# A change to a kernel

A Trainium2 kernel in Tile. Each change is traced through the code before it is run; then its result is given, and at the end why.

## The inputs

From the reference program:

~~~python
D_MODEL = 1024
BATCH = 1
SEQ = 1024
DEPTH = 1
GRID_W = 64
HEAD_DIM_A = 128
N_Q_HEADS_A = 8
N_KV_HEADS_A = 2
ROPE_THETA = 10000.0
Q_BLOCK = 128
HEAD_DIM_B = 64
N_HEADS_PER_DIL = 4
DIL_PAIRS = ((128, 1), (512, 4), (2048, 16))
N_HEADS_B = N_HEADS_PER_DIL * len(DIL_PAIRS)
BAND_BLOCK = 64
N_REL_BUCKETS = 32
REL_MAX_DIST = 1024
D_FF = 4 * D_MODEL
D_PLE = 256
NORM_EPS = 1e-6
NEG_INF = -1e30
SPLIT_SIZES = (
    N_Q_HEADS_A * HEAD_DIM_A,
    N_KV_HEADS_A * HEAD_DIM_A,
    N_KV_HEADS_A * HEAD_DIM_A,
    N_HEADS_B * HEAD_DIM_B,
    N_HEADS_B * HEAD_DIM_B,
    N_HEADS_B * HEAD_DIM_B,
    D_MODEL,
    D_MODEL,
)
D_IN_PROJ = sum(SPLIT_SIZES)
kernel_name = "hybrid_gqa_axialrope_dilated_swa_sqrelu_ple"
_drawn_inputs = setup_inputs
def setup_inputs(seed: int = 0) -> dict:
    key = jax.random.key(seed)
    ks = jax.random.split(key, 20)
    f32 = jnp.float32
    def w(k, shape, fan_in):
        return jax.random.normal(k, shape, f32) * (fan_in ** -0.5)
    def gain(k, shape):
        return 1.0 + 0.05 * jax.random.normal(k, shape, f32)
    return {
        "x": jax.random.normal(ks[0], (BATCH, SEQ, D_MODEL), f32),
        "p": jax.random.normal(ks[1], (DEPTH, BATCH, SEQ, D_PLE), f32),
        "norm_mix_g": gain(ks[2], (DEPTH, D_MODEL)),
        "w_in": w(ks[3], (DEPTH, D_MODEL, D_IN_PROJ), D_MODEL),
        "b_gate": 0.02 * jax.random.normal(ks[4], (DEPTH, 2 * D_MODEL), f32),
        "q_norm_g": gain(ks[5], (DEPTH, HEAD_DIM_A)),
        "k_norm_g": gain(ks[6], (DEPTH, HEAD_DIM_A)),
        "rel_bias": 0.5 * jax.random.normal(ks[7], (N_REL_BUCKETS, N_HEADS_B), f32),
        "w_out_a": w(ks[8], (DEPTH, N_Q_HEADS_A * HEAD_DIM_A, D_MODEL), N_Q_HEADS_A * HEAD_DIM_A),
        "w_out_b": w(ks[9], (DEPTH, N_HEADS_PER_DIL * HEAD_DIM_B, D_MODEL), N_HEADS_PER_DIL * HEAD_DIM_B),
        "w_out": w(ks[10], (DEPTH, D_MODEL, D_MODEL), D_MODEL),
        "norm_mlp_g": gain(ks[11], (DEPTH, D_MODEL)),
        "w_ff1": w(ks[12], (DEPTH, D_MODEL, D_FF), D_MODEL),
        "w_ff2": w(ks[13], (DEPTH, D_FF, D_MODEL), D_FF),
        "norm_ple_g": gain(ks[14], (DEPTH, D_MODEL)),
        "w_ple_gate": w(ks[15], (DEPTH, D_MODEL, D_MODEL), D_MODEL),
        "w_ple": w(ks[16], (DEPTH, D_PLE, D_MODEL), D_PLE),
        "final_norm_g": gain(ks[17], (D_MODEL,)),
    }
def setup_inputs(seed=0):
    import zlib
    import numpy as np
    out = dict(_drawn_inputs(seed))
    spreads = {}
    factors = {'norm_mix_g': 8.0,
     'b_gate': 8.0,
     'q_norm_g': 8.0,
     'k_norm_g': 8.0,
     'norm_ple_g': 200.0,
     'norm_mlp_g': 6.028,
     'p': 3.615,
     'w_ple_gate': 5.135,
     'w_ple': 3.623}
    for name, (base, spread) in spreads.items():
        noise = np.random.default_rng([zlib.crc32(name.encode()), seed]).standard_normal(out[name].shape)
        drawn = base * np.exp(spread * noise) if base else spread * noise
        out[name] = __import__('jax').numpy.asarray(drawn.astype(out[name].dtype))
    for name, factor in factors.items():
        out[name] = (out[name] * factor).astype(out[name].dtype)
    return out
~~~

## The kernel

This version passes the check below. Parts that the changes do not touch are left out, as marked.

~~~python
import math
from contextlib import ExitStack
import numpy as np
import concourse.bass as bass
import concourse.tile as tile
from concourse import mybir
from concourse.masks import make_identity
F32 = mybir.dt.float32
F32R = mybir.dt.float32r
I32 = mybir.dt.int32
AF = mybir.ActivationFunctionType
ALU = mybir.AluOpType
AX = mybir.AxisListType
P = 128
S = 1024
D = 1024
NT = S // P
KD = D // P
GRID_W = 64
HA, HKV, DA = 8, 2, 128
# ... lines 21 to 24 left out
FF = 4096
DPLE = 256
EPS = 1e-6
# ... lines 28 to 31 left out
C_QA, C_KA, C_VA = 0, 1024, 1280
C_QB, C_KB, C_VB = 1536, 2304, 3072
C_GA = 3840
# ... lines 35 to 40 stand in the diff
    n = np.abs(rel)
    max_exact = nb // 2
    large = max_exact + (np.log(np.maximum(n, 1) / max_exact)
                         / math.log(REL_MAX_DIST / max_exact)
                         * (nb - max_exact)).astype(np.int32)
    large = np.minimum(large, nb - 1)
    return ret + np.where(n < max_exact, n, large).astype(np.int32)
def shape_constants():
    inv = np.power(np.float32(ROPE_THETA), -np.arange(0, 64, 2, dtype=np.float32) / np.float32(64))
    tok = np.arange(S)
    cos = np.zeros((S, 2, 2, 32), np.float32)
    sin = np.zeros((S, 2, 2, 32), np.float32)
    for half, pos in enumerate((tok // GRID_W, tok % GRID_W)):
# ... lines 54 to 64 left out
class Ring:
    def __init__(self, slots):
        self.slots, self.i = list(slots), 0
    def next(self):
        s = self.slots[self.i % len(self.slots)]
        self.i += 1
        return s
class Region:
    def __init__(self, tc, name, dtype, side, space=None):
        kw = {"space": space} if space is not None else {"side": side}
        self.pool = tc.alloc_tile_pool(name=name, bufs=1, **kw)
        self.name, self.dtype, self.n = name, dtype, 0
    def take(self, n):
        self.n += 1
        t = self.pool.tile([P, n], self.dtype, name=f"{self.name}{self.n}")
        return t[:, :]
    def ring(self, k, n):
        return Ring([self.take(n) for _ in range(k)])
    def close(self):
        self.pool.release()
def v3(ap, k):
    return ap.rearrange("p (k c) -> p k c", k=k)
class Winograd:
    SIDE = {1: "a11", 2: "a12", 3: "s4", 4: "a22", 5: "s1", 6: "s2", 7: "s3"}
    def __init__(self, layer, units, ps, outs, sums, operand, a22_units=1):
        self.l, self.nc, self.a22_units = layer, layer.nc, a22_units
        self.units, self.ps, self.outs, self.sums, self.operand = units, ps, outs, sums, operand
    def half(self, n):
# ... lines 93 to 95 left out
        return tuple(v3(self.units.next(), 8) for _ in range(2))
# ... lines 97 to 101 left out
        for i, src in enumerate((x, y)):
            self.l.split(*self.cut(o, i), src)
        return self.cut(o, 0), self.cut(o, 1)
    def early(self, j, w):
        raw = v3(self.l.raw2.next(), KD)
# ... lines 107 to 114 left out
        own = self.half(1024)
# ... lines 116 to 124 left out
        ps = self.ps.next()
# ... lines 126 to 128 left out
    def pair(self, j, ops, finish, dil=1):
        return Pair(self, j, ops, finish, dil)
    def run(self, jobs, cur=None):
        jobs = list(jobs)
        for i, (j, w, finish, dil) in enumerate(jobs):
            if cur is None:
                cur = self.early(j, w)
            p = self.pair(j, cur[2], finish, dil)
            if i == 0:
                self.late(*cur)
            p.mm(1, 2)
            cur = self.early(*jobs[i + 1][:2]) if i + 1 < len(jobs) else None
            p.mm(6, 5)
            p.first()
            if cur:
                self.late(*cur)
            p.mm(7, 3, 4)
            p.second()
class Pair:
    def __init__(self, wino, j, ops, finish, dil):
        self.w, self.nc, self.j, self.o, self.p, self.finish, self.dil = wino, wino.nc, j, ops, {}, finish, dil
# ... lines 150 to 156 left out
    def add(self, out, a, i, op=ALU.add):
# ... lines 158 to 170 left out
class Layer:
    def __init__(self, tc, io, scratch):
        self.tc, self.nc, self.io, self.dr = tc, tc.nc, io, scratch
    def load(self, out, in_):
        self.nc.sync.dma_start(out, in_)
    def split(self, hi, lo, src, eng=None):
        self.nc.scalar.activation(hi, src, AF.Copy)
        (eng or self.nc.vector).tensor_tensor(out=lo, in0=src, in1=hi.bitcast(F32), op=ALU.subtract)
# ... lines 179 to 187 left out
    def rsqrt(self, y, x, t):
        v = self.nc.vector
        v.tensor_scalar(y.bitcast(I32), x.bitcast(I32), 1, None, op0=ALU.logical_shift_right)
        v.tensor_scalar(y.bitcast(I32), y.bitcast(I32), -1, 0x5F3759DF, op0=ALU.mult, op1=ALU.add)
        for _ in range(3):
            v.tensor_tensor(out=t, in0=y, in1=y, op=ALU.mult)
            v.scalar_tensor_tensor(t, t, -0.5, x, op0=ALU.mult, op1=ALU.mult)
            v.scalar_tensor_tensor(y, t, 1.5, y, op0=ALU.add, op1=ALU.mult)
    def row_rstd(self, x, junk):
        sm = self.small.next()
        ss, xe, y, t = (sm[:, i:i + 1] for i in range(4))
# ... lines 199 to 202 left out
    def norm_tile(self, x, gain, xs, ps, hi, lo, junk=None):
        nc = self.nc
        r = self.row_rstd(x, xs if junk is None else junk)
        nc.vector.scalar_tensor_tensor(xs, x, r, gain, op0=ALU.mult, op1=ALU.mult)
# ... lines 207 to 210 left out
        self.load(out, bass.AP(tensor=g.tensor, offset=g.offset, ap=[[0, P], [1, g.shape[0]]]))
    def w_chunk(self, w, c0, ring, kd=KD, cols=P):
        raw = v3(self.raw.next(), kd)
        self.load(raw, w[:, c0:c0 + cols].rearrange("(k p) c -> p k c", p=P))
        hi, lo = v3(ring.next(), kd), v3(ring.next(), kd)
        self.split(hi, lo, raw)
        return hi, lo
    def w_rows(self, w, r0, c0, cols, ring, eng=None):
        n = 1024 // cols
        raw = v3(self.raw.next(), n)
        self.load(raw, w[r0 * P:(r0 + n) * P, c0:c0 + cols].rearrange("(k p) c -> p k c", p=P))
        hi, lo = v3(ring.next(), n), v3(ring.next(), n)
# ... lines 223 to 229 left out
    def run(self):
        tc, nc, io = self.tc, self.nc, self.io
        base = Region(tc, "base", F32, "left")
        self.ident = base.take(128)
# ... lines 234 to 236 left out
        self.rq = base.take(64)
        self.qss = base.take(64)
        self.qtmp = base.take(64)
        raw = base.take(4096)
        self.raw = Ring([raw[:, 1024 * i:1024 * i + 1024] for i in range(4)])
        self.raw2 = Ring([raw[:, 2048 * i:2048 * i + 2048] for i in range(2)])
        self.gain = base.ring(1, 1024)
        self.g_ring = Ring([base.take(1024), self.gain.slots[0]])
        pad = Region(tc, "pad", F32, "right")
        pad.take(8)
        psum = Region(tc, "psum", F32, None, space=bass.MemoryType.PSUM)
        self.psum = psum.take(4096)
# ... lines 249 to 255 stand in the diff
        pad.close()
        psum.close()
        base.close()
    def mix_inputs(self):
        tc, nc, io = self.tc, self.nc, self.io
        rh = Region(tc, "rh", F32R, "right")
        hT = [v3(rh.take(8192), KD) for _ in range(2)]
        wt = rh.ring(N_WT, 1024)
        w_in = io["w_in"][0]
        ps_v, ps_t = Ring(self.bank[:4]), Ring(self.bank2[2:])
        fw = Region(tc, "fw", F32, "left")
        fx = fw.take(5 * 1024)
        slots = [fx[:, 1024 * i:1024 * i + 1024] for i in range(5)]
# ... lines 269 to 278 left out
        def weights_b(i):
            wb.extend(self.w_rows(w_in, 4 * i, C_VB + 512, 256, w_ring))
        def v_mm(y, w):
            ps = ps_v.next()[:, :512 if w is wa else 256]
            sl = slice(y * P, (y + 1) * P)
# ... lines 284 to 286 left out
        def v_out(ps, y, w):
            sl = slice(y * P, (y + 1) * P)
            n = 512 if w is wa else 256
            st = vst.next()[:, :n]
# ... lines 291 to 312 left out
        xs, rs = {}, {}
        def fetch(t):
            xs[t] = x_ring.next()
            self.load(xs[t], io["x"][0, t * P:(t + 1) * P, :])
        def rstd(ts):
            sm = self.small.next()
            ss, xe, y, tt = (sm[:, 2 * i:2 * i + 2] for i in range(4))
# ... lines 320 to 326 left out
        def norm(t):
            sl = slice(t * P, (t + 1) * P)
# ... lines 329 to 334 left out
        def differences(t):
            f0, f1 = xs[t], xs[t + 4]
            b11, b21, b12, b22 = (y[:, o:o + 512] for y in (f0, f1) for o in (0, 512))
            sl = slice(t * P, (t + 1) * P)
# ... lines 339 to 388 left out
        own = [slots[4]]
# ... lines 390 to 396 left out
        wv.close()
        fz = Region(tc, "fz", F32, "left")
        own.append(fz.take(1024))
        wi.run(jobs, cur)
        fz.close()
        ht.close()
# ... lines 403 to 417 stand in the diff
        self.s_ring, self.pt_ring = fb.ring(6, 512), fb.ring(6, 512)
        def gate_half(c, h):
            if h == 0:
                self.gw = self.w_chunk(w_in, C_GA + c * P, wt)
                self.gst = self.g_ring.next()
            w, st, ps = self.gw, self.gst, self.bank[h if c == 2 * N_GW else 0]
            hs = slice(h * 512, h * 512 + 512)
            for k in range(KD):
                self.mm3([ps], (w[0][:, k, :], w[1][:, k, :]), [(hT[0][:, k, hs], hT[1][:, k, hs])],
                         k == 0, k == KD - 1)
# ... lines 428 to 436 left out
        def operands(g, pair):
            qT, kT, vv = q_ring.next(), k_ring.next(), v_ring.next()
            self.load_qk(g, pair, qT, kT)
# ... lines 440 to 442 left out
            return qT, kT, v3(vv, 9)
        steps = [(g, pair, m) for g in range(3) for pair in range(2) for m in range(4 if g < 2 else 2)]
        got = {(0, 0): operands(0, 0)}
        fill = gates()
# ... lines 447 to 453 stand in the diff
                if step:
                    g, pair, m = step
                    if m == 0 and (g, pair) != (2, 1):
# ... lines 457 to 465 left out
                sc_ = new if step else None
                if n in (9, 17, 21):
                    self.store_nd((9, 17, 21).index(n))
# ... lines 469 to 491 stand in the diff
        tab = tmp[0:64, 3 * NOFF:3 * NOFF + P]
        nc.vector.memset(tab, 0.0)
        nc.gpsimd.dma_start(hot, io["bucket_hot"].rearrange("p (g n) -> p g n", g=3))
        nc.gpsimd.dma_start(tab[0:N_REL_BUCKETS, 0:12], io["rel_bias"])
        nc.vector.memset(tab[32:33, 0:12], -BIG)
        for g in range(3):
            pb = ps.next()[:, :NOFF]
            nc.tensor.matmul(pb, lhsT=tab, rhs=hot[:, g, :], start=True, stop=True)
            o = st[:, NOFF * (g % 2):NOFF * (g % 2) + NOFF]
            nc.vector.tensor_scalar(o, pb, -1.0, None, op0=ALU.mult)
# ... lines 502 to 529 left out
    def load_v(self, g, pair, vv):
        nc = self.nc
        src = self.dr["vb"][g][:, pair * P:(pair + 1) * P]
# ... lines 533 to 551 left out
    def scores_b(self, step, qT, kT, vv):
# ... lines 553 to 556 left out
        ps = self.ps_sc.next()
        for j, (i, w0, _) in enumerate(tiles):
# ... lines 559 to 563 left out
        for j, (i, _, _) in enumerate(tiles):
            lo = 64 if g == 0 and i == 0 else 0
            hi = 192 if g == 0 and i == NT - 1 else nk
# ... lines 567 to 579 left out
    def turn_b(self, step, p, vv):
        nc = self.nc
        pts = []
        for hh in range(2):
            pp, pt = self.ps_pt.next(), self.pt_ring.next()
# ... lines 585 to 595 left out
        for j, (_, _, vt) in enumerate(tiles):
# ... lines 597 to 620 left out
    def weights_b(self, mix):
# ... lines 622 to 628 left out
        mx, z, tt = (mix[:, 288 + 32 * i:320 + 32 * i].rearrange("p (t h) -> p t h", t=NT) for i in range(3))
# ... lines 630 to 634 left out
        v.tensor_tensor(out=z, in0=e[:, 0], in1=den[:, 0], op=ALU.mult)
        for g in (1, 2):
            v.tensor_tensor(out=tt, in0=e[:, g], in1=den[:, g], op=ALU.mult)
            v.tensor_tensor(out=z, in0=z, in1=tt, op=ALU.add)
        v.reciprocal(z, z)
        for g in range(3):
            v.tensor_tensor(out=e[:, g], in0=e[:, g], in1=z, op=ALU.mult)
        pw = self.ps_w[0:96, 0:P]
        nc.tensor.transpose(pw, w, self.ident)
# ... lines 644 to 653 stand in the diff
                for hh in range(2):
                    self.load(w[64 * hh:64 * hh + 64, :],
                              bass.AP(tensor=wd.tensor, offset=wd.offset + (HG * g + 2 * pair + hh) * S,
                                      ap=[[0, 64], [1, S]]))
                v.tensor_tensor(out=u, in0=u, in1=w, op=ALU.mult)
                if g:
                    v.tensor_tensor(out=acc, in0=acc, in1=u, op=ALU.add)
# ... lines 661 to 667 stand in the diff
        self.gain_row(own, g)
# ... lines 669 to 677 stand in the diff
        ph = v3(ps, n)
        v.tensor_tensor(out=v3(t1[:, :w], n), in0=ph, in1=cos.unsqueeze(1).to_broadcast([P, n, DA]), op=ALU.mult)
        for part in range(2):
            o, i = part * 32, (1 - part) * 32
            for hf in range(2):
                a, b = hf * 64 + o, hf * 64 + i
# ... lines 684 to 711 stand in the diff
                self.rope(ps[:, :n * P], n, tc_[:, t, :], ts_[:, t, :], t1, t2)
                if blk == 0:
                    xe, y, tt = sm[:, 2:4], sm[:, 4:6], sm[:, 6:8]
                    nc.vector.tensor_scalar(xe, sm[:, 0:2], 1.0 / DA, EPS, op0=ALU.mult, op1=ALU.add)
                    self.rsqrt(y, xe, tt)
# ... lines 717 to 736 stand in the diff
        self.oA = [v3(self.ro.take(8192), HA) for _ in range(2)]
# ... lines 738 to 758 stand in the diff
            ps = s_ps.next()
            self.mm3([ps[:, 0:512], ps[:, 512:1024]], (q[0][:, sl], q[1][:, sl]),
                     [tuple(self.kT[i][:, kv, c * 512:(c + 1) * 512] for i in range(2)) for c in range(2)],
# ... lines 762 to 768 stand in the diff
            return p
        def weights(u, probs, kc, o):
            pp = t_ps.next()
            for j in range(4):
                nc.tensor.transpose(pp[:, j * P:(j + 1) * P], probs[j][:, kc * P:(kc + 1) * P], self.ident)
            pt = pt_ring.next()
            pt = (pt[:, 0:512], pt[:, 512:1024])
            self.split(pt[0], pt[1], pp)
            return u, pt, kc, o
        def values(u, pt, kc, o):
            kv = u // 2 // (HA // HKV)
            self.mm3([o], tuple(self.vA[i][:, kc, kv * P:(kv + 1) * P] for i in range(2)), [pt],
                     kc == 0, kc == NT - 1)
        def finish(u, o):
            h, half = divmod(u, 2)
            ou, rb = ou_ring.next(), rb_ring.next()
            nc.scalar.activation(ou, o, AF.Copy)
            rden = dens[u][:, 4:8]
            nc.vector.reciprocal(rden, dens[u][:, 0:4])
            for j in range(4):
                self.load(self.dr["rd"][u, j], rden[:, j:j + 1])
            rd = self.dr["rd"][u]
            self.load(rb, bass.AP(tensor=rd.tensor, offset=rd.offset, ap=[[0, P], [1, 512]]))
            nc.vector.tensor_tensor(out=ou, in0=ou, in1=rb, op=ALU.mult)
            hs = slice(half * 512, half * 512 + 512)
            self.split(self.oA[0][:, h, hs], self.oA[1][:, h, hs], ou)
# ... lines 795 to 797 left out
        def flush():
            while late:
                args = late.pop(0)
                values(*args)
                if args[2] == NT - 1:
                    finish(args[0], args[3])
        for u in range(nu + 1):
            nxt = []
            if u < nu:
                dens[u] = den_ring.next()
# ... lines 808 to 813 stand in the diff
                    new = [weights(u - 1, probs, kc, o) for kc in (2 * j, 2 * j + 1)]
                    flush()
                    late += new
            probs = nxt
# ... lines 818 to 824 stand in the diff
            ob = self.raw.next()
            self.load(ob, self.dr["ob"][pair])
            self.split(self.oB[0][:, pair, :], self.oB[1][:, pair, :], ob)
    def mix_outputs(self):
        tc, nc, io = self.tc, self.nc, self.io
        rm, rwt, wo0 = (Region(tc, n, d, "left") for n, d in (("m", F32), ("rwt", F32R), ("wo", F32R)))
        self.left = [rm, rwt, wo0]
        m = v3(rm.take(8192), KD)
        wt = rwt.ring(8, 1024)
        wo = [(wo0.take(1024), wo0.take(1024)) for _ in range(4)]
# ... lines 835 to 837 left out
        for c in range(KD):
            wa = self.w_chunk(io["w_out_a"][0], c * P, wt)
            raw = v3(self.raw.next()[:, :256], 2)
# ... lines 841 to 855 left out
            nc.vector.tensor_tensor(out=ga, in0=ga, in1=ya, op=ALU.mult)
            nc.vector.tensor_tensor(out=gb, in0=gb, in1=yb, op=ALU.mult)
            nc.vector.tensor_tensor(out=m[:, c, :], in0=ga, in1=gb, op=ALU.add)
        fg.close()
        self.ro.close()
        self.rc = Region(tc, "rc", F32R, "right")
# ... lines 862 to 868 stand in the diff
        gm = self.gain.next()
        self.gain_row(gm, io["norm_mlp_g"][0])
        for k in range(KD):
            if k >= 4:
                s = self.wc.next()
                wo.append((s[:, :1024], s[:, 1024:]))
            raw = self.raw.next()
            self.load(raw, io["w_out"][0][k * P:(k + 1) * P, :])
            self.split(wo[k][0], wo[k][1], raw)
        ps_m, ps_t = Ring(self.bank2[:2]), Ring(self.bank2[2:])
        def scale(t, x, xs):
            r = self.row_rstd(x, xs)
            nc.vector.scalar_tensor_tensor(xs, x, r, gm, op0=ALU.mult, op1=ALU.mult)
        def turn(t, xs):
            sl = slice(t % 4 * P, t % 4 * P + P)
            ps = ps_t.next()
            for k in range(KD):
                nc.tensor.transpose(ps[:, k * P:(k + 1) * P], xs[:, k * P:(k + 1) * P], self.ident)
            for i in range(2):
                nc.scalar.activation(hf[2 * i + t // 4][:, :, sl], v3(ps[:, 512 * i:512 * i + 512], 4), AF.Copy)
        for t in range(NT):
            sl = slice(t * P, (t + 1) * P)
            x, xs = x_ring.next(), x_ring.next()
# ... lines 892 to 908 left out
        for region in self.left[::-1]:
            region.close()
    def up(self):
        tc, nc, io = self.tc, self.nc, self.io
        w1 = io["w_ff1"][0]
        left = []
        def pair_tile(name, n):
            region = Region(tc, name, F32R, "left")
            left.append(region)
            return [tuple(v3(region.take(2048), 4) for _ in range(2)) for _ in range(n)]
        b11, b21 = pair_tile("ha", 2)
        b22, t1 = pair_tile("hb", 2)
        t2, t3, t4 = pair_tile("hc", 3)
        f11, f12, f21, f22 = (v3(a, 4) for a in self.hf)
        tiles = [a[:, o:o + 1024] for a in (self.hf[i] for i in (0, 3, 1, 2)) for o in (0, 1024)]
        s_hf, s_own = tiles[6:], [self.g_ring.slots[0], self.rs]
        def presplit():
# ... lines 926 to 932 stand in the diff
                    self.load(raw, src[:, o:o + 512])
                    self.split(hi, raw.bitcast(F32R), raw)
                    yield
                    for i, a in enumerate((hi.bitcast(F32), raw)):
                        self.load(self.dr[name][k, i, :, o:o + 512], a)
        pre = presplit()
        def relu2(j, i, u):
# ... lines 940 to 954 stand in the diff
        n_pair = FF // 256
        wi = Winograd(self, Ring([x[:, o:o + 1024] for x in self.wc.slots for o in (0, 1024)]), Ring(self.bank),
                      Ring(tiles[:6]), lambda j: s_hf if j and j % 2 == 0 else s_own,
                      {1: b11, 2: b21, 3: b22, 4: t4, 5: t1, 6: t2, 7: t3}, a22_units=2)
        self.split(*b11, f11)
        self.split(*b21, f21)
# ... lines 961 to 963 left out
        self.split(*t1, f11)
        x1 = wi.early(*job(1)[:2])
# ... lines 966 to 972 left out
        a, b = wi.pair(0, x0[2], relu2), wi.pair(1, x1[2], relu2)
# ... lines 974 to 978 left out
        wi.late(*x1)
        a.mm(7, 3, 4)
        a.second()
        cur = wi.early(*job(2)[:2])
        b.mm(7, 3, 4)
        b.second()
        wi.run([job(j) for j in range(2, n_pair)], cur)
        for region in left[::-1]:
            region.close()
    def down(self):
        tc, nc, io = self.tc, self.nc, self.io
        w2 = io["w_ff2"][0]
        v, g = nc.vector, nc.gpsimd
# ... lines 992 to 998 stand in the diff
        x = self.x = st
        def fetch(b):
            t = [v3(raw.next(), 2) for _ in range(4)]
            r0 = 4 * b
            for i in range(2):
                self.load(t[i], self.dr["u"][r0 + 2 * i:r0 + 2 * i + 2].rearrange("c p t -> p c t"))
                self.load(t[2 + i], w2[(r0 + 2 * i) * P:(r0 + 2 * i + 2) * P, :].rearrange("(c p) d -> p c d", p=P))
            return t
        def plan(b, t):
            a11, a12, a21, a22 = (t[i][:, :, 512 * j:512 * j + 512] for j in range(2) for i in range(2))
            b11, b12, b21, b22 = (t[2 + i][:, :, 512 * j:512 * j + 512] for i in range(2) for j in range(2))
            s1, s2, s3, s4, t1, t2, t3, t4 = (v3(a, 2) for a in st)
            h = g if b else v
            g.tensor_tensor(out=s1, in0=a21, in1=a22, op=ALU.add)
            h.tensor_tensor(out=t1, in0=b12, in1=b11, op=ALU.subtract)
            g.tensor_tensor(out=s2, in0=s1, in1=a11, op=ALU.subtract)
            h.tensor_tensor(out=t2, in0=b22, in1=t1, op=ALU.subtract)
            g.tensor_tensor(out=s4, in0=a12, in1=s2, op=ALU.subtract)
            g.tensor_tensor(out=s3, in0=a11, in1=a21, op=ALU.subtract)
            h.tensor_tensor(out=t3, in0=b22, in1=b12, op=ALU.subtract)
            h.tensor_tensor(out=t4, in0=t2, in1=b21, op=ALU.subtract)
            return [(0, a11, b11), (1, a12, b21), (4, s1, t1), (5, s2, t2), (2, s4, b22), (6, s3, t3), (3, a22, t4)]
        def cut(src, eng=None):
            d = self.wc.next()
            hi, lo = v3(d[:, :1024], 2), v3(d[:, 1024:], 2)
            self.split(hi, lo, src, eng)
            return hi, lo
        def product(i, a, b, first):
            ca, cb = cut(a), cut(b)
            for h in range(2):
                ps = ps_r.next()
                for q in range(2):
                    sl = slice((2 * h + q) * P, (2 * h + q + 1) * P)
                    for k in range(2):
                        self.mm3([ps[:, q * 512:(q + 1) * 512]], (ca[0][:, k, sl], ca[1][:, k, sl]),
                                 [(cb[0][:, k, :], cb[1][:, k, :])], k == 0, k == 1)
                o = acc[i][:, h * 1024:(h + 1) * 1024]
                if first:
# ... lines 1037 to 1045 stand in the diff
            for i, a in enumerate(halves(home)):
                nc.gpsimd.dma_start(a, src[i])
            return halves(home)
        def fetch_u(home, n, i):
            nc.gpsimd.dma_start(v3(home, 2), self.dr["us"][2 * n:2 * n + 2, i].rearrange("c p t -> p c t"))
            return v3(home, 2)
        def fetch_x(*rows):
            for r in rows:
# ... lines 1054 to 1070 stand in the diff
        self.gain_row(gp, io["norm_ple_g"][0])
        wg = [fetch_hl(wc[1], wgs[0])]
        fetch_x(7)
        wg += [fetch_hl(wc[2 + i], wgs[1 + i]) for i in range(2)]
        def gather(t, c, add, sub=()):
            p = slice(t % 4 * 512, t % 4 * 512 + 512)
            o = x[t][:, 512 * c:512 * c + 512]
            for i in add:
                v.tensor_tensor(out=o, in0=o, in1=acc[i][:, p], op=ALU.add)
# ... lines 1080 to 1091 left out
        def row(r):
            sl = slice(r * P, (r + 1) * P)
# ... lines 1094 to 1099 left out
        ple = Ple(self, gp, wg, wc[4:], pa, [self.raw.slots[i] for i in (0, 1, 2)], self.raw.slots[3])
        with tc.manual_schedule(engines={mybir.EngineType.PE}):
# ... lines 1102 to 1105 left out
            fa.close()
            rg = Region(tc, "rg", F32R, "left")
            rg_ = [rg.take(2048) for _ in range(7)]
            for r in range(4, NT):
                if r == 4:
                    wg += [fetch_hl(rg_[i], wgs[3 + i]) for i in range(5)]
                    ple.wp = [fetch_hl(rg_[5 + i], self.dr["wps"][i]) for i in range(2)]
                row(r)
# ... lines 1114 to 1125 stand in the diff
        self.l, self.nc, self.gain, self.wg = layer, layer.nc, gain, wg
# ... lines 1127 to 1133 stand in the diff
        l.load(pr, l.io["p"][0, 0, t * P:(t + 1) * P, :])
# ... lines 1135 to 1169 stand in the diff
            for k in range(KD):
                l.mm3([pg], (hi[:, k, :], lo[:, k, :]), [tuple(w[:, cs] for w in self.wg[k])], k == 0, k == KD - 1)
            nc.scalar.activation(s[:, cs], pg, AF.Sigmoid)
            for k in range(2):
                l.mm3([pp], (pT[0][:, k, :], pT[1][:, k, :]), [tuple(w[:, cs] for w in self.wp[k])], k == 0, k == 1)
# ... lines 1175 to 1180 stand in the diff
        l.rsqrt(r, xe, tt)
        for c in range(2):
            cs = slice(c * 512, c * 512 + 512)
            v.scalar_tensor_tensor(y[:, cs], s[:, cs], r, self.gf[:, cs], op0=ALU.mult, op1=ALU.mult)
            l.load(l.io["out"][0][t * P:(t + 1) * P, cs], y[:, cs])
_INS = ["x", "p", "norm_mix_g", "w_in", "b_gate", "q_norm_g", "k_norm_g", "rel_bias",
        "w_out_a", "w_out_b", "w_out", "norm_mlp_g", "w_ff1", "w_ff2",
        "norm_ple_g", "w_ple_gate", "w_ple", "final_norm_g"]
def build(nc, shapes):
    io = {}
    for name, (shape, dt) in shapes.items():
        io[name[3:]] = nc.dram_tensor(name, shape, dt, kind="ExternalInput").ap()
    io["out"] = nc.dram_tensor("out_0_dram", (1, S, D), F32, kind="ExternalOutput").ap()
    scratch = {}
# ... lines 1195 to 1201 stand in the diff
        Layer(tc, io, scratch).run()
def kernel(**inputs):
    import concourse.bacc as bacc
# ... lines 1205 to 1216 left out
~~~

## The check

Each version is built for the chip and then run in the instruction-level simulator with its race detector on. The run must end, and the outputs must be finite and agree with the reference within bounds. A version can fail by a data race, a semaphore race, a deadlock, NaN or inf, wrong values, a read of memory that it has not written, or a refusal by the build. The simulator fills memory that was never written with NaN and refuses most reads of bytes that still belong to an earlier tile. Tile gives a tile its slot at its first write; tiles of one tag take their slots in the order in which the code first writes them, while other ready work may be reordered; a deadlock over slots is found when the kernel is built.

## Change 1, to the kernel above

~~~diff
--- before.py
+++ after.py
@@ -35,6 +35,7 @@
 NOFF = 512
 N_WT = 10
 N_GW = 7
+PLAIN = 1
 def _bucket(rel):
     nb = N_REL_BUCKETS // 2
     ret = (rel > 0).astype(np.int32) * nb
@@ -249,7 +250,6 @@
         self.bank = [self.psum[:, i * 512:(i + 1) * 512] for i in range(8)]
         self.bank2 = [self.psum[:, i * 1024:(i + 1) * 1024] for i in range(4)]
         self.mix_inputs()
-        self.attend_a()
         self.mix_outputs()
         self.up()
         self.down()
@@ -403,15 +403,13 @@
         fw.close()
         sc = [self.psum[:, o:o + 1024].rearrange("p (h k) -> p h k", h=2) for o in (2048, 3072)]
         self.ps_sc, self.ps_pt, self.ps_u = Ring(sc), Ring(self.bank[2:4]), Ring(self.bank[1:2])
-        fq = Region(tc, "fq", F32, "right")
-        q_ring, k_ring = [fq.take(1024)], [fq.take(1152)]
-        fm = Region(tc, "fm", F32, "right")
-        q_ring = Ring(q_ring + [fm.take(1024)])
-        k_ring = Ring(k_ring + [fm.take(1152)])
+        fq, fm, fk = (Region(tc, n, F32, "right") for n in ("fq", "fm", "fk"))
+        qk = fq.take(1024), fq.take(1152)
         u_ring = self.u_ring = fm.ring(2, 1024)
         tabs = [v3(fm.take(1024), NT) for _ in range(2)]
         gtmp = fm.take(256)
         self.nd = fm.take(192).rearrange("p (g i e) -> p g i e", g=3, i=NT)
+        q_ring, k_ring = (Ring([a, fk.take(n)]) for a, n in zip(qk, (1024, 1152)))
         fb = Region(tc, "fb", F32, "left")
         bias = fb.take(3584)
         v_ring = fb.ring(3, 1152)
@@ -447,7 +445,8 @@
         with tc.manual_schedule(engines={mybir.EngineType.PE}):
             for _ in range(2 * KD):
                 next(fill)
-            self.rope_tables("k_norm_g", tabs, gtmp)
+            for _ in self.rope_tables("k_norm_g", tabs, gtmp):
+                pass
             sc_, pt_ = None, None
             for n in range(len(steps) + 2):
                 step = steps[n] if n < len(steps) else None
@@ -469,23 +468,27 @@
             for _ in fill:
                 pass
         fb.close()
+        fk.close()
         self.kv = Region(tc, "kv", F32R, "left")
         self.kT = [v3(self.kv.take(2048), HKV) for _ in range(2)]
         self.vA = [v3(self.kv.take(2048), NT) for _ in range(2)]
+        self.rq_pools = [Region(tc, "rq0", F32R, "left")]
+        self.qr = [[self.rq_pools[0].take(1024) for _ in range(2)]]
+        self.fp1 = Region(tc, "fp1", F32, "left")
+        self.p_late = [self.fp1.take(1024) for _ in range(4)]
+        halves = [a[:, o:o + 512] for a in self.p_late for o in (0, 512)]
+        t_ring, stage = Ring(halves[:6]), Ring(halves[6:])
         fa = Region(tc, "fa", F32, "left")
+        mix = fa.take(512)
         tabs = [v3(fa.take(1024), NT) for _ in range(2)] + tabs
-        t_ring = fa.ring(4, 512)
-        stage = fa.ring(2, 512)
-        mix = fa.take(512)
-        self.rope_tables("q_norm_g", tabs[:2], gtmp)
-        self.qkv_a(w_in, wt, hT, tabs, t_ring, stage, lambda: self.weights_b(mix),
-                   self.merge_b(Ring([a[:, :S] for r in (q_ring, k_ring, u_ring) for a in r.slots])))
-        fa.close()
-        fm.close()
-        fq.close()
-        self.rq_pool = Region(tc, "rq", F32R, "left")
-        self.qr = [[self.rq_pool.take(1024) for _ in range(2)] for _ in range(2)]
-        rh.close()
+        beside = self.merge_b(qk[0], Ring([qk[1][:, :S]] + u_ring.slots))
+        with tc.manual_schedule(engines={mybir.EngineType.PE}):
+            self.qkv_a(w_in, wt, hT, tabs, gtmp, t_ring, stage, lambda: self.weights_b(mix), beside)
+            fa.close()
+            fm.close()
+            fq.close()
+            rh.close()
+            self.attend_a()
     def bias_rows(self, tmp, st, ps):
         nc, io = self.nc, self.io
         hot = v3(tmp[0:64, :3 * NOFF], 3)
@@ -644,10 +647,9 @@
         rows = mix[0:96, 384:512]
         nc.vector.tensor_copy(rows, pw)
         self.load(self.dr["wd"].rearrange("g h (t p) -> (g h t) p", p=P), rows)
-    def merge_b(self, ring):
+    def merge_b(self, acc, ring):
         v, wd = self.nc.vector, self.dr["wd"]
         for pair in range(2):
-            acc = ring.next()
             for g in range(3):
                 u, w = ring.next() if g else acc, ring.next()
                 self.load(u, self.dr["ub"][g, pair])
@@ -661,7 +663,7 @@
                 if g == 2:
                     self.load(self.dr["ob"][pair], acc)
                 yield
-    def rope_tables(self, name, tabs, gtmp):
+    def rope_tables(self, name, tabs, gtmp, eng=None):
         nc, io = self.nc, self.io
         g = io[name][0]
         own, other = gtmp[:, 0:P], gtmp[:, P:2 * P]
@@ -669,9 +671,11 @@
         for part in range(2):
             self.load(other.rearrange("p (h i d) -> p h i d", h=2, i=2)[:, :, part, :],
                       bass.AP(tensor=g.tensor, offset=g.offset + 32 * (1 - part), ap=[[0, P], [64, 2], [1, 32]]))
-        for tab, src, gg in ((tabs[0], "rope_cos", own), (tabs[1], "rope_sin", other)):
+        for tab, src in zip(tabs, ("rope_cos", "rope_sin")):
             self.load(tab, io[src].rearrange("(t p) d -> p t d", p=P))
-            nc.gpsimd.tensor_tensor(out=tab, in0=tab, in1=gg.unsqueeze(1).to_broadcast([P, NT, P]), op=ALU.mult)
+        for tab, gg in zip(tabs, (own, other)):
+            yield (eng or nc.gpsimd).tensor_tensor(out=tab, in0=tab, in1=gg.unsqueeze(1).to_broadcast([P, NT, P]),
+                                                   op=ALU.mult)
     def rope(self, ps, n, cos, sin, t1, t2):
         v = self.nc.vector
         w = n * DA
@@ -684,28 +688,41 @@
                 v.tensor_tensor(out=v3(t2[:, :w], n)[:, :, a:a + 32], in0=ph[:, :, b:b + 32],
                                 in1=sin[:, a:a + 32].unsqueeze(1).to_broadcast([P, n, 32]), op=ALU.mult)
         v.tensor_tensor(out=t1[:, :w], in0=t1[:, :w], in1=t2[:, :w], op=ALU.add)
-    def qkv_a(self, w_in, wt, hT, tabs, t_ring, stage, after_kv, beside):
+    def qkv_a(self, w_in, wt, hT, tabs, gtmp, t_ring, stage, after_kv, beside):
         nc = self.nc
-        ps_a, ps_t = Ring(self.bank[4:]), Ring(self.bank[2:4] + self.bank[:1])
+        ps_a, ps_t = Ring(self.bank[4:]), Ring(self.bank[2:4])
         self.ps_w = self.bank[1]
+        q_tabs = self.rope_tables("q_norm_g", tabs[:2], gtmp, nc.vector)
+        self.turns = []
+        def turn(blk, t, t1, n):
+            sl = slice(t * P, (t + 1) * P)
+            pp = ps_t.next()[:, :n * P]
+            for h in range(n):
+                nc.tensor.transpose(pp[:, h * P:(h + 1) * P], t1[:, h * P:(h + 1) * P], self.ident)
+            if blk == 0:
+                self.split(self.kT[0][:, :, sl], self.kT[1][:, :, sl], v3(pp, 2))
+            else:
+                st, h0 = stage.next(), (blk - 1) * 4
+                nc.scalar.activation(st, pp, AF.Copy)
+                self.load(self.dr["qd"][h0:h0 + 4, :, sl].rearrange("h p t -> p h t"), v3(st, 4))
         for blk in range(3):
             c0 = (C_KA, C_QA, C_QA + 512)[blk]
             w = []
             for kk in range(4):
                 w += self.w_rows(w_in, 2 * kk, c0, 512, wt)
-            if blk == 1:
-                after_kv()
             for t in range(NT):
                 sl = slice(t * P, (t + 1) * P)
                 ps = ps_a.next()
                 for k in range(KD):
                     self.mm3([ps], (hT[0][:, k, sl], hT[1][:, k, sl]), [w[k]], k == 0, k == KD - 1)
+                if len(self.turns) == 2:
+                    self.turns.pop(0)()
                 t1, t2 = t_ring.next(), t_ring.next()
                 n = 2 if blk == 0 else 4
                 tc_, ts_ = (tabs[2], tabs[3]) if blk == 0 else (tabs[0], tabs[1])
                 sm = self.small.next()
                 for h in range(n):
-                    ss = sm[:, h:h + 1] if blk == 0 else self.qss[:, t * HA + (blk - 1) * 4 + h:][:, 0:1]
+                    ss = sm[:, h:h + 1] if blk == 0 else self.q_scale(self.qss, 4 * blk - 4 + h, t)
                     nc.scalar.activation(t2[:, h * P:(h + 1) * P], ps[:, h * P:(h + 1) * P], AF.Square, accum_out=ss)
                 if blk == 0:
                     self.split(self.vA[0][:, t, :], self.vA[1][:, t, :], ps[:, 256:512])
@@ -717,20 +734,28 @@
                     for h in range(2):
                         nc.vector.tensor_scalar(t1[:, h * P:(h + 1) * P], t1[:, h * P:(h + 1) * P],
                                                 y[:, h:h + 1], None, op0=ALU.mult)
-                pp = ps_t.next()[:, :n * P]
-                for h in range(n):
-                    nc.tensor.transpose(pp[:, h * P:(h + 1) * P], t1[:, h * P:(h + 1) * P], self.ident)
-                if blk == 0:
-                    self.split(self.kT[0][:, :, sl], self.kT[1][:, :, sl], v3(pp, 2))
-                else:
-                    st, h0 = stage.next(), (blk - 1) * 4
-                    nc.scalar.activation(st, pp, AF.Copy)
-                    if blk == 1 and t > 0:
-                        next(beside, None)
-                    self.load(self.dr["qd"][h0:h0 + 4, :, sl].rearrange("h p t -> p h t"), v3(st, 4))
-        nc.vector.tensor_scalar(self.qss, self.qss, 1.0 / DA, EPS, op0=ALU.mult, op1=ALU.add)
-        self.rsqrt(self.rq, self.qss, self.qtmp)
-        nc.vector.tensor_scalar(self.rq, self.rq, DA ** -0.5, None, op0=ALU.mult)
+                self.turns.append(lambda a=(blk, t, t1, n): turn(*a))
+                if blk == 0 and t >= NT - 2:
+                    next(q_tabs)
+                if blk == 1 and t == 2:
+                    after_kv()
+                if blk == 1 and t >= 4 or blk == 2 and t < 2:
+                    next(beside)
+                if blk == 2 and t == 3:
+                    self.load_q(0)
+            if blk:
+                x, r, tt = (a[:, 32 * blk - 32:32 * blk] for a in (self.qss, self.rq, self.qtmp))
+                nc.vector.tensor_scalar(x, x, 1.0 / DA, EPS, op0=ALU.mult, op1=ALU.add)
+                self.rsqrt(r, x, tt)
+                nc.vector.tensor_scalar(r, r, DA ** -0.5, None, op0=ALU.mult)
+    @staticmethod
+    def q_scale(a, h, t):
+        i = h // 4 * 32 + 4 * t + h % 4
+        return a[:, i:i + 1]
+    def load_q(self, h):
+        raw, q = self.raw.next(), self.qr[h % 2]
+        self.load(raw, self.dr["qd"][h])
+        self.split(q[0], q[1], raw)
     def attend_a(self):
         tc, nc = self.tc, self.nc
         self.ro = Region(tc, "ro", F32R, "right")
@@ -738,21 +763,18 @@
         self.oB = [v3(self.ro.take(2048), 2) for _ in range(2)]
         rp = Region(tc, "rp", F32R, "right")
         pt_ring = rp.ring(6, 1024)
-        f0, f1, fp = (Region(tc, n, F32, "left") for n in ("fp0", "fp1", "fp"))
-        p_ring = Ring([f.take(1024) for f in (f0, f1) for _ in range(4)])
+        self.rq_pools.append(Region(tc, "rq1", F32R, "left"))
+        self.qr.append([self.rq_pools[1].take(1024) for _ in range(2)])
+        f0, fp = (Region(tc, n, F32, "left") for n in ("fp0", "fp"))
+        p_ring = Ring([f0.take(1024) for _ in range(4)] + self.p_late)
         ou_ring, rb_ring = fp.ring(3, 512), fp.ring(3, 512)
         den_ring = fp.ring(4, 8)
         s_ps, t_ps, o_ps = Ring(self.bank2[:2]), Ring(self.bank[4:7]), Ring(self.bank[7:])
-        qh = {}
         def scores(u, j):
             h, half = divmod(u, 2)
-            if half == 0 and j == 0:
-                q = self.qr[h % 2]
-                raw = self.raw.next()
-                self.load(raw, self.dr["qd"][h])
-                self.split(q[0], q[1], raw)
-                qh[h] = q
-            q = qh[h]
+            if half == 0 and j == 0 and h:
+                self.load_q(h)
+            q = self.qr[h % 2]
             kv = h // (HA // HKV)
             t = half * 4 + j
             sl = slice(t * P, (t + 1) * P)
@@ -762,7 +784,7 @@
                      True, True)
             nm = self.small.next()[:, 0:1]
             nc.vector.tensor_reduce(out=nm, in_=ps, axis=AX.X, op=ALU.max, negate=True)
-            r = self.rq[:, t * HA + h:t * HA + h + 1]
+            r = self.q_scale(self.rq, h, t)
             nc.vector.tensor_tensor(out=nm, in0=nm, in1=r, op=ALU.mult)
             p = p_ring.next()
             nc.scalar.activation(p, ps, AF.Exp, bias=nm, scale=r, accum_out=dens[u][:, j:j + 1])
@@ -808,6 +830,8 @@
             for j in range(4):
                 if u < nu:
                     nxt.append(scores(u, j))
+                if self.turns:
+                    self.turns.pop(0)()
                 if u > 0:
                     if j == 0:
                         o = o_ps.next()
@@ -818,7 +842,7 @@
             if u == 1:
                 self.merged_b()
         flush()
-        for region in (rp, fp, f1, f0, self.rq_pool, self.kv):
+        for region in (rp, fp, f0, self.rq_pools[1], self.fp1, self.rq_pools[0], self.kv):
             region.close()
     def merged_b(self):
         for pair in range(2):
@@ -862,7 +886,7 @@
         self.rf = [Region(tc, n, F32, "right") for n in ("rfa", "rfb")]
         fx = Region(tc, "fx", F32, "right")
         self.wc = self.rc.ring(6, 2048)
-        self.hf = [self.rf[i].take(2048) for i in (0, 1, 1, 0)]
+        self.hf = [self.rf[i].take(2048) for i in (0, 0, 1, 1)]
         hf = [v3(a, 4) for a in self.hf]
         self.rs = self.rf[1].take(1024)
         x_ring = fx.ring(4, 1024)
@@ -926,7 +950,7 @@
             spare = self.gain.next()
             raw, hi = spare[:, :512], spare[:, 512:].bitcast(F32R)
             w2, wg, wp = io["w_ff2"][0], io["w_ple_gate"][0], io["w_ple"][0]
-            chunks = [("w2s", k, w2[FF - 512 + k * P:][:P]) for k in range(4)]
+            chunks = [("w2s", k, w2[512 * PLAIN + k * P:][:P]) for k in range(4)]
             chunks += [("wgs", k, wg[k * P:][:P]) for k in range(KD)] + [("wps", k, wp[k * P:][:P]) for k in range(2)]
             for name, k, src in chunks:
                 for o in (0, 512):
@@ -940,15 +964,14 @@
             nc.scalar.activation(u, u, AF.Relu)
             nc.scalar.activation(u, u, AF.Square)
             c = 2 * j + i
-            next(pre, None)
-            if c < FF // P - 4:
+            if c // 4 != PLAIN:
                 self.load(self.dr["u"][c], u)
+                next(pre, None)
                 return
             hi = self.gain.next()
-            hi, lo = hi.bitcast(F32R), u.bitcast(F32R)
-            self.split(hi, lo, u)
-            for n, a in enumerate((hi.bitcast(F32), u)):
-                self.load(self.dr["us"][c - FF // P + 4, n], a)
+            self.split(hi.bitcast(F32R), u.bitcast(F32R), u)
+            for n, a in enumerate((hi, u)):
+                self.load(self.dr["us"][c % 4, n], a)
         def job(j):
             return j, w1[:, 256 * j:256 * j + 256], relu2, 1
         v = nc.vector
@@ -992,7 +1015,7 @@
         fs, fa, fr = (Region(tc, n, F32, s) for n, s in (("fsum", "left"), ("facc", "left"), ("fraw", "right")))
         st = [fs.take(1024) for _ in range(8)]
         acc = [fa.take(2048) for _ in range(7)]
-        raw = Ring([self.raw2.slots[0], self.hf[2], self.raw2.slots[1], self.hf[1], self.hf[0], self.hf[3]]
+        raw = Ring([self.raw2.slots[0], self.hf[2], self.hf[3], self.raw2.slots[1], self.hf[1], self.hf[0]]
                    + [fr.take(2048) for _ in range(2)])
         ps_r = Ring(self.bank2)
         nb = FF // 512
@@ -1037,9 +1060,9 @@
                     nc.scalar.activation(o, ps, AF.Copy)
                 else:
                     v.tensor_tensor(out=o, in0=o, in1=ps, op=ALU.add)
-        for b in range(nb - 1):
-            for i, pa, pb in plan(b, fetch(b)):
-                product(i, pa, pb, b == 0)
+        for n, b in enumerate([b for b in range(nb) if b != PLAIN]):
+            for i, pa, pb in plan(n, fetch(b)):
+                product(i, pa, pb, n == 0)
         def halves(home):
             return home[:, :1024], home[:, 1024:]
         def fetch_hl(home, src):
@@ -1054,17 +1077,17 @@
                 self.load(x[r], self.dr["x1"][r * P:(r + 1) * P, :])
         for region in (fr, *self.rf[::-1]):
             region.close()
-        rpa, rw = Region(tc, "rpa", F32R, "right"), Region(tc, "rw", F32R, "right")
-        pa = rpa.ring(2, 512)
-        rw_ = [rw.take(2048) for _ in range(7)]
+        rw = [Region(tc, f"rw{i}", F32R, "right") for i in range(4)]
+        homes = [[r.take(2048) for _ in range(n)] for r, n in zip(rw, (2, 2, 2, 1))]
+        pa = rw[1].ring(2, 512)
         wc = [self.wc.slots[(self.wc.i + 2 + i) % 6] for i in range(6)]
         w2s, wgs = self.dr["w2s"], self.dr["wgs"]
-        u = [[fetch_u(home, n, i) for n, home in enumerate(homes)] for i, homes in enumerate((rw_[1:3], rw_[5:]))]
-        w = [fetch_hl(rw_[0], w2s[0])]
+        u = [[fetch_u(home, n, i) for n, home in enumerate(homes)] for i, homes in enumerate((homes[0], homes[2]))]
+        w = [fetch_hl(homes[3][0], w2s[0])]
         fetch_x(0, 4, 1, 5)
-        w.append(fetch_hl(rw_[3], w2s[1]))
+        w.append(fetch_hl(homes[1][0], w2s[1]))
         fetch_x(3)
-        w.append(fetch_hl(rw_[4], w2s[2]))
+        w.append(fetch_hl(homes[1][1], w2s[2]))
         fetch_x(2, 6)
         w.append(fetch_hl(wc[0], w2s[3]))
         gp = self.gain.next()
@@ -1114,12 +1137,14 @@
                 if r == 4:
                     ple.scale(0)
                 elif r == 6:
-                    ple.turn(0)
+                    ple.turn_p(0)
+                    ple.turn_x(0)
                     ple.scale(1)
-            rw.close()
+            rw[3].close()
+            rw[2].close()
             fy = Region(tc, "fy", F32, "right")
-            ple.run(fy.ring(12, 1024))
-        for region in (rg, fs, fy, rpa, self.rc):
+            ple.run(fy.ring(6, 1024))
+        for region in (rg, fs, fy, *rw[1::-1], self.rc):
             region.close()
 class Ple:
     def __init__(self, layer, gain, wg, act, pa, xs, p):
@@ -1127,7 +1152,7 @@
         self.act, self.pa, self.xs = Ring(act), pa, Ring(xs)
         self.p_ring = Ring([p[:, 256 * i:256 * i + 256] for i in range(4)])
         self.ps_t, self.ps_g, self.ps_p = Ring(layer.bank2[:1]), Ring(layer.bank[2:6]), Ring(layer.bank[6:])
-        self.n, self.ready = {}, {}
+        self.n, self.pT, self.act_of = {}, {}, {}
     def scale(self, t):
         l, nc = self.l, self.nc
         pr, xs, x = self.p_ring.next(), self.xs.next(), l.x[t]
@@ -1135,35 +1160,34 @@
         r = l.row_rstd(x, xs)
         nc.vector.scalar_tensor_tensor(xs, x, r, self.gain, op0=ALU.mult, op1=ALU.mult)
         self.n[t] = pr, xs
-    def turn(self, t):
+    def turn_p(self, t):
         l, nc = self.l, self.nc
-        pr, xs = self.n.pop(t)
-        ps = self.ps_t.next()
+        pr, _ = self.n[t]
+        ps = self.ps_g.next()
         for c in range(2):
             nc.tensor.transpose(ps[:, c * P:(c + 1) * P], pr[:, c * P:(c + 1) * P], l.ident)
-        pu, unit = self.pa.next(), self.act.next()
-        pT = [v3(pu[:, 256 * i:256 * i + 256], 2) for i in range(2)]
+        pu = self.pa.next()
+        self.pT[t] = pT = [v3(pu[:, 256 * i:256 * i + 256], 2) for i in range(2)]
         l.split(pT[0], pT[1], v3(ps[:, :256], 2))
-        ps = self.ps_t.next()
+    def turn_x(self, t):
+        l, nc = self.l, self.nc
+        _, xs = self.n.pop(t)
+        unit, ps = self.act.next(), self.ps_t.next()
         for k in range(KD):
             nc.tensor.transpose(ps[:, k * P:(k + 1) * P], xs[:, k * P:(k + 1) * P], l.ident)
-        hi, lo = (v3(unit[:, 1024 * i:1024 * i + 1024], KD) for i in range(2))
+        self.act_of[t] = hi, lo = [v3(unit[:, 1024 * i:1024 * i + 1024], KD) for i in range(2)]
         l.split(hi, lo, v3(ps, KD))
-        self.ready[t] = pT, hi, lo
     def run(self, st):
         l, self.st = self.l, st
         self.gf = l.g_ring.slots[0]
         l.gain_row(self.gf, l.io["final_norm_g"])
         for t in range(NT):
-            if t + 1 < NT:
-                self.turn(t + 1)
-            if t + 2 < NT:
-                self.scale(t + 2)
-            self.finish(t, *self.ready.pop(t))
-    def finish(self, t, pT, hi, lo):
+            self.finish(t)
+    def finish(self, t):
         l, nc, v = self.l, self.nc, self.nc.vector
         s, y = self.st.next(), self.st.next()
         sm = l.small.next()
+        pT, (hi, lo) = self.pT.pop(t), self.act_of.pop(t)
         for c in range(2):
             cs = slice(c * 512, c * 512 + 512)
             pg, pp = self.ps_g.next(), self.ps_p.next()
@@ -1175,6 +1199,11 @@
             v.tensor_tensor(out=s[:, cs], in0=s[:, cs], in1=pp, op=ALU.mult)
             v.tensor_tensor(out=s[:, cs], in0=s[:, cs], in1=l.x[t][:, cs], op=ALU.add)
             nc.scalar.activation(y[:, cs], s[:, cs], AF.Square, accum_out=sm[:, c:c + 1])
+            if c == 0 and t + 1 < NT:
+                self.turn_p(t + 1)
+                self.turn_x(t + 1)
+            if c == 1 and t + 2 < NT:
+                self.scale(t + 2)
         xe, r, tt = sm[:, 2:3], sm[:, 3:4], sm[:, 4:5]
         v.tensor_tensor(out=xe, in0=sm[:, 0:1], in1=sm[:, 1:2], op=ALU.add)
         v.tensor_scalar(xe, xe, 1.0 / D, EPS, op0=ALU.mult, op1=ALU.add)
@@ -1195,7 +1224,7 @@
     for name, shape in (("vb", (3, S, 256)), ("qb", (3, 2, P, S)), ("kb", (3, 2, P, S)),
                         ("row", (3, HG, NOFF)), ("vec", (3, HG, P, NOFF)),
                         ("ub", (3, 2, P, S)), ("nd", (3, S, 2 * HG)), ("wd", (3, HG, S)), ("ob", (2, P, S)), ("gd", (16, P, S)), ("qd", (HA, P, S)),
-                        ("rd", (2 * HA, 4, P)), ("x1", (S, D)), ("u", (FF // P - 4, P, S)),
+                        ("rd", (2 * HA, 4, P)), ("x1", (S, D)), ("u", (FF // P, P, S)),
                         ("us", (4, 2, P, S)), ("w2s", (4, 2, P, D)), ("wgs", (KD, 2, P, D)), ("wps", (2, 2, P, D))):
         scratch[name] = nc.dram_tensor("s_" + name, shape, F32, kind="Internal").ap()
     with tile.TileContext(nc) as tc:
~~~

### Trace

1. Hunks in order.
 - `PLAIN = 1` is added. `attend_a` moves from `run` into `mix_inputs`.
 - Regions fq/fm/fk are re-cut. `rope_tables` becomes a generator.
 - The tail of `mix_inputs`: rq0, fp1 and fa on the left, t_ring/stage as halves of `p_late`, a PE manual schedule over `qkv_a` and `attend_a`.
 - `merge_b` takes a fixed acc.
 - `qkv_a`: deferred turns, ps_t on banks 2 and 3, q tables by steps, a new qss layout, `load_q`.
 - `attend_a`: rq1, p_ring of f0 then p_late, turns inside the loop, close order.
 - `hf` moves to regions (0,0,1,1).
 - `presplit` takes w2 rows from `512 * PLAIN`; `relu2` treats block PLAIN as the special block.
 - `down`: raw ring order, block loop, rw cut into four regions.
 - Ple: `turn_p`, `turn_x`, `finish`, fy of 6.
 - Scratch `u` grows to 32 chunks.

2. Do the generators of `qkv_a` give as many values as are asked? `rope_tables` yields twice, and `next(q_tabs)` runs at blk 0, t = 6 and 7. `merge_b` yields 2 × 3 = 6, and `next(beside)` runs at blk 1, t = 4..7 and blk 2, t = 0, 1: six. The last `self.load(self.dr["ob"][pair], acc)` stands before its yield, so it is emitted. `after_kv` at blk 1, t = 2 writes `wd` before the first `next(beside)`.

3. Do deferred turns lose their slots? t_ring has six halves, two per tile, so tile i reuses those of i-3. The turn of i-3 is popped at iteration i-1, when `len(self.turns) == 2`. First trips: i = 2 pops 0, i = 3 pops 1 and takes the slots of 0. The last: turns 22 and 23 remain, and scores(0,0) and scores(0,1) each pop one. The p_late slots enter p_ring at u = 1, after both. Turns touch p_late, kT, ident and qd, none in the closed fa, fm, fq or rh.

4. Is head 0 complete at `self.load_q(0)`? It runs at index 19. The turn of blk 1's last tile is index 15, popped at 17, so every store to qd[0..3] precedes it. q_scale: h = 7, t = 7 gives 32 + 28 + 3 = 63; blk 2 scales columns 32:64. Layout and readers agree.

5. Can the fixed PE order lock? scores(0,1) fills banks 2 and 3, then turn 23 takes one of them and waits for that exp. The exp writes f0, whose space may await fa, whose last reader is rope 23 on VectorE; that needs only matmul 23, earlier on PE. No cycle shows. weights(u-1) is emitted before scores(u+1) reuses those p slots.

6. Space at the new qkv peak. Known base: 512 + 768 + 16384 + 8192 = 25856. Right: 106496 + 8704 + 18176 + 32 = 133408. Left: 32768 + 8192 + 16384 + 10240 = 67584. Sum 226848. The old attend peak is 25856 + 32 + 81920 + 24576 + 32768 + 16384 + 32768 + 12416 = 226720. Growth is 128 bytes, and 2528 remain below 224 KiB; the DMA scratch and base's left-out lines 234 to 236 still come off that. The total cannot be closed exactly; a small risk stays. Left closes are fp, f0, rq1, fp1, rq0, kv: reverse of opening.

7. `down`: blocks 0, 2..7 with n = 0..6; `first` is n == 0. Block 1's activations go to `us[c % 4]`, c = 4..7 giving 0..3, and w2s starts at row 512. The pairing agrees. Every u chunk fetched (c outside 4..7) is stored.

8. Does `presplit` still finish? It has 4 + 8 + 2 = 14 chunks, two column halves each: 28 steps. The body is `self.load(raw, ...)`, `self.split(...)`, `yield`, and only afterwards `self.load(self.dr[name][k, i, :, o:o + 512], a)`. The store of step m is therefore emitted by call m + 1, and 29 calls are needed. Formerly `next(pre, None)` stood before the test and ran for all 32 values of c. Now it stands inside `if c // 4 != PLAIN:`, which holds for 32 - 4 = 28 values.

9. By hand: call 1 loads step 1. Call 15 stores step 14 and loads step 15. Call 28, at c = 31, stores step 27 and loads step 28. Step 28 is ("wps", k = 1, o = 512). Its two stores, to wps[1, 0, :, 512:1024] and wps[1, 1, :, 512:1024], are never emitted. The printed lines after `wi.run` go directly to closing regions, with no draining call. Some lines of `up` between 961 and 978 are left out; only an extra `next(pre)` there would alter this, and none is printed.

10. Who reads those bytes? `ple.wp = [fetch_hl(rg_[5 + i], self.dr["wps"][i]) for i in range(2)]` at r == 4 copies both halves of wps[1], then `self.wp[k]` with `cs` 512:1024 is the moving operand of `pp` for c = 1. wps is an Internal DRAM tensor with no other writer printed. The read meets unwritten memory, NaN in the simulator, and would poison half of every output row.

11. A second consequence of the moved block: does the gain slot still hold a pending step? `spare = self.gain.next()` and `hi = self.gain.next()` name the same slot, since the ring has one. After c = 3, step 4 (w2s, k = 1, o = 512) is split in `spare` but not stored. c = 4..7 then write `self.split(hi.bitcast(F32R), ...)` over the whole slot without calling `next(pre)`. At c = 8 the pending stores emit activations of c = 7 into w2s[1, :, :, 512:1024]. Tile orders these accesses, so this is no race, but those weights are wrong and finite. In the old code the call at c = 28 ran before the slot was taken and drained step 28, so neither fault existed.

12. The rest, briefly. `turn_p` uses a ps_g bank, `turn_x` bank2[0]; pa has two slots, and `finish(t)` for c = 0 reads pT before t + 1 is turned. act is popped per t. fy's six slots hold three tiles. rw[3] and rw[2] close in order while pa stays in rw[1].

13. Weighing: two faults are certain on every schedule from the printed lines. The overwritten w2s columns would show only in the final comparison. The missing wps store is met earlier, when the Ple weights are fetched from DRAM bytes nobody wrote; it would otherwise surface as NaN. The forecast is a failure by a read of never-written memory, with NaN as the nearest alternative label and wrong values behind it.

Verdict before the run: it reads memory that it has not written, or goes out of bounds (chance of passing: 3 in 100).

### Result

The version produced NaN or inf.

~~~text
NonfiniteError: s_wps has 65536 nan elements, 50%
~~~

## Trying a fix

Step 9 found it: the 65536 NaN elements of `s_wps` are 128 × 512, 50% of one fetched 128 × 1024 slice of wps[1]. Step 11 gives the w2s sibling. A repair can finish each step within its call; moving `yield` behind the stores cures both.

~~~diff
--- before.py
+++ after.py
@@ -957,7 +957,7 @@
                     self.load(raw, src[:, o:o + 512])
                     self.split(hi, raw.bitcast(F32R), raw)
-                    yield
                     for i, a in enumerate((hi.bitcast(F32), raw)):
                         self.load(self.dr[name][k, i, :, o:o + 512], a)
+                    yield
         pre = presplit()
         def relu2(j, i, u):
~~~

The 28 calls now emit all 28 steps with their stores, and nothing is pending in the gain slot when c = 4..7 take it. Tile orders the next writer of that slot after the stores. No space is added. The run had already reached the fetch of wps, so the build accepted the slots. What remains untested is the tail: the re-cut `Ple`, its rings and the final comparison. These recount cleanly. Chance of passing: 88 in 100.

The patched version passed the check.

The run confirms that the NaN is gone and the outputs agree with the reference; it was not run on a chip. The patch cures the fault: all 28 steps are stored. One `yield` closes both holes, but the `w2s` one was never tested alone. Given up is the spacing of a whole call between a step's `self.split` and its stores. The build and the comparison also bear out the re-cut `Ple`. No other printed place needs mending.

## Why change 1 failed

The rule, from the check's own statement, is that the simulator fills never-written memory with NaN, so every scratch byte that is fetched needs a store that was really emitted. The passing kernel was protected by 32 unconditional calls, more than the 29 that its late stores needed.

The rule of the second fault is that a buffer may be reused only once its pending stores are in the program: Tile orders the accesses that the code emits, and cannot put a later store before the overwrite.

A chip would be harmed (not run): by the code, nothing fills those weights, so the matmul takes whatever DRAM holds.

The trace in hindsight. The fault and its place were forecast rightly; the result came under the label NaN or inf, which step 13 held as the nearest alternative. Steps 8 and 9 decided it.

Step 10 is false in "would poison half of every output row". `finish` adds `sm[:, 0:1]` and `sm[:, 1:2]`, and the resulting `r` scales both column halves, so whole rows would be poisoned.

Step 11's second fault follows from the code, but the message does not show it. The patched version lacks it, since step 4 is stored before c = 4..7 take the slot.

Step 9 relied on no hidden `next(pre)` in left-out lines, and the message bears that out. Step 6's open space doubt is settled for the build, since the patched version keeps those regions and passes.

To carry over. When a generator's store comes after its `yield`, and its `next` call moves under a condition, count the calls against steps plus one, and check what overwrites its buffer while a step is pending.
